# A change to a kernel

A Trainium2 kernel in raw Bass. Each change is traced through the code before it is run; then its result is given, and at the end why.

## The inputs

From the reference program:

~~~python
D_MODEL = 1024
BATCH = 1
SEQ = 256
DEPTH = 2
A_HEADS = 4
A_DK = 64
A_DV = 64
B_HEADS = 8
B_GROUPS = 2
B_HPG = B_HEADS // B_GROUPS
B_DH = 64
C_HEADS = 4
C_DH = 64
MIX_WIDTH = A_HEADS * A_DV + B_HEADS * B_DH + C_HEADS * C_DH
D_FF = 4 * D_MODEL
ROPE_THETA = 500000.0
ROT_DIM = B_DH // 4
EPS = 1e-6
NEG_BIG = -1e30
POS_BIG = 1e30
TINY = 1e-30
HGRN_CHUNK = 64
CMP_BLOCK = 32
CMP_STRIDE = 16
CMP_HIDDEN = 128
SEL_BLOCK = 64
SEL_TOPK = 16
WINDOW = 512
NSA_QBLOCK = 64
FOX_QBLOCK = 128
IN_SPLIT = (
    A_HEADS * A_DK, A_HEADS * A_DK, A_HEADS * A_DV, A_HEADS * A_DV,
    B_HEADS * B_DH,
    B_GROUPS * B_DH, B_GROUPS * B_DH,
    B_GROUPS * B_DH, B_GROUPS * B_DH,
    B_GROUPS * B_DH, B_GROUPS * B_DH,
    3 * B_HEADS,
    C_HEADS * C_DH, C_HEADS * C_DH, C_HEADS * C_DH, C_HEADS,
)
IN_WIDTH = sum(IN_SPLIT)
CTX_LEN = 256
GRID_W = 64
HALF = 0.5
D_FF_2 = 2816
N_ADA = 9
CONV_CH = 384
CONV_K = 31
N_HEADS = 8
Q_LORA = 384
KV_LORA = 256
QK_NOPE = 64
def setup_inputs(seed=0):
    out = dict(first_inputs(seed))
    for name, value in second_inputs(seed + 1).items():
        if name != "x":
            out[name + "_2"] = value
    return out
def setup_inputs(seed=0):
    import zlib
    import numpy as np
    out = dict(_drawn_inputs(seed))
    spreads = {}
    factors = {'norm1_g': 2.701,
     'hgrn_lb_logits': 4.128,
     'hgrn_onorm_g': 7.458,
     'nsa_qn_g': 8.0,
     'nsa_kn_g': 8.0,
     'nsa_cmp_pos': 8.0,
     'fox_qn_g': 8.0,
     'fox_kn_g': 8.0,
     'fox_fb': 54.104,
     'ctx_2': 8.0,
     'c_ctx_2': 3.484,
     'b_ada_2': 5.036,
     'g_ffn1_2': 8.0,
     'g_mix_2': 8.0,
     'b_dw_2': 63.257,
     'ln_g_conv_2': 64.0,
     'ln_b_conv_2': 64.0,
     'b_pw_conv_2': 50.68,
     'g_qnorm_2': 8.0,
     'w_uq_2': 4.855,
     'g_kvnorm_2': 8.0,
     'b_fourier_2': 57.067,
     'b_bgate_2': 41.358,
     'g_ffn2_2': 8.0,
     'g_final_2': 7.745}
    for name, (base, spread) in spreads.items():
        noise = np.random.default_rng([zlib.crc32(name.encode()), seed]).standard_normal(out[name].shape)
        drawn = base * np.exp(spread * noise) if base else spread * noise
        out[name] = jnp.asarray(drawn.astype(out[name].dtype))
    for name, factor in factors.items():
        out[name] = (out[name] * factor).astype(out[name].dtype)
    return out
~~~

## The kernel

This version passes the check below. Parts that the changes do not touch are left out, as marked.

~~~python
from contextlib import ExitStack
import itertools
import numpy as np
import concourse.bass as bass
from concourse import mybir
F32 = mybir.dt.float32
U32 = mybir.dt.uint32
F32R = mybir.dt.float32r
ALU = mybir.AluOpType
ACT = mybir.ActivationFunctionType
AX_X = mybir.AxisListType.X
P = 128
D = 1024
# ... lines 14 to 33 left out
QH = 8
# ... lines 35 to 37 left out
ATTN_SCALE = float(QK) ** -0.5
G4 = 4
# ... lines 40 to 46 stand in the diff
class Segment:
    def __init__(self, pattern, chunk, times, at):
        self.pattern, self.chunk, self.times, self.at = pattern, chunk, times, at
class Group:
    def __init__(self, m, at, i, per):
        self.m, self.at, self.i, self.per = m, at, i, per
class Unit:
    def __init__(self, kind, tt, h=0, g=0, j=0, first=False, last=False):
        self.kind, self.tt, self.h, self.g, self.j = kind, tt, h, g, j
        self.first, self.last = first, last
SLOTS = 4
SLOT_TILES = 8
# ... lines 59 to 62 left out
ADA_CHUNKS = tuple(sum(t) for t in ADA_TICKS)
# ... lines 64 to 66 left out
ADA_FROM = [0] + list(itertools.accumulate(ADA_QUADS))
# ... lines 68 to 72 left out
ROWS_AT = {"ffn1": sum(ADA_CHUNKS) - ROW_TILES}
ROWS_AT["ffn1_out"] = ROWS_AT["ffn1"] + FF2
# ... lines 75 to 80 stand in the diff
    for l in range(DEPTH):
        order += [("in_t", l, 18, (8,), (0,)), ("in_a", l, 7, (8, 8), ()), ("cmp", l, 1, (8,), ()),
                  ("ada", l, ADA_CHUNKS[l], (8,), ()), ("wo", l, 8, (8,), (0,)),
                  ("up", l, FF1, (8,), (0,)), ("down", l, 8, (8,) * 4, (0, 1, 2, 3))]
    for l in range(DEPTH):
        rows = (8,) if l == 0 else ()
        order += [("ffn1", l, FF2, (8, 8) + rows, (0, 1)), ("ffn1_out", l, 8, (8, 8, 6) + rows, (0, 1, 2)),
                  ("conv_in", l, CT, (8, 8), (0, 1)), ("lat_in", l, 10, (8,), (0,)),
                  ("uq", l, QH, (3,), ()), ("uk", l, QH, (2,), ()), ("uv", l, 1, (8,), ()),
                  ("mrg_conv", l, 8, (3, 8), (1,)), ("mrg_four", l, 8, (4, 8), (1,)), ("mrg_mla", l, 8, (4, 8), (1,)),
                  ("mix_out", l, 8, (8,), (0,)), ("ffn2", l, FF2, (8, 8) + rows, (0, 1)),
# ... lines 92 to 98 stand in the diff
            group += n
    return plan
PLAN = stream_plan()
def period(chunks):
    return next(n for n in range(2, 2 * SLOTS + 1, 2) if n * chunks % SLOTS == 0)
def segments():
    out, seen, pos = [], {}, 0
    for lin in PLAN.values():
        pattern = lin.tiles if len(set(lin.tiles)) > 1 else lin.tiles[:1]
# ... lines 108 to 124 left out
    at, out = 0, {}
# ... lines 126 to 129 left out
CONST_SETS = [columns(c) for c in (CONST_ALL, CONST_1, CONST_2)]
# ... lines 131 to 208 left out
        for name, (at, n) in at_of.items():
# ... lines 210 to 243 left out
        for name, (at, n) in at_of.items():
# ... lines 245 to 248 left out
def tiles(w):
# ... lines 250 to 258 left out
def pack_stream(a):
# ... lines 260 to 284 left out
        for which in range(2):
# ... lines 286 to 295 left out
    def feed_forward(l, name):
        up = zip(tiles(a[f"w1_{name}_2"][l]), tiles(a[f"w3_{name}_2"][l]))
# ... lines 298 to 333 left out
class Semaphores:
    def __init__(self, sem):
# ... lines 336 to 397 left out
        self.crow = sem("crow")
# ... lines 399 to 423 left out
        self.ada_t = sem("ada_t")
# ... lines 425 to 431 stand in the diff
        self.split_normed = sem("split_normed")
# ... lines 433 to 438 left out
def kernel_program(nc, streams, consts, params, x_cm, ctx_cm, out_cm, blocks=(1, 2)):
    with ExitStack() as stack:
        free = [-(-nc.sbuf_base // 32) * 32]
        def sb(name, shape, dt=F32):
            at = free[0]
            free[0] += -(-4 * int(np.prod(shape[1:])) // 32) * 32
            assert free[0] <= nc.sbuf_usable_end, name
# ... lines 446 to 454 stand in the diff
        hid = sb("hid", [P, FF2 * 2 * T])
        hid_at = free[0] - 4 * FF2 * 2 * T
        work_at = free[0]
        work = sb("work", [P, 14336])
        up_hi = nc.alloc_sbuf_tensor_at("up_hi", [P, FF1, T], F32R, offset=hid_at)
        up_lo = nc.alloc_sbuf_tensor_at("up_lo", [P, FF1, T], F32R, offset=work_at + 4 * 4608)
        hid_hi = nc.alloc_sbuf_tensor_at("hid_hi", [P, FF2, 2 * T], F32R, offset=hid_at)
        hid_lo_a = nc.alloc_sbuf_tensor_at("hid_lo_a", [P, FF2 - 2, 2 * T], F32R, offset=work_at + 4 * 4096)
        hid_lo_b = nc.alloc_sbuf_tensor_at("hid_lo_b", [P, 2, 2 * T], F32R, offset=work_at + 4 * 2048)
# ... lines 464 to 467 left out
        crow = con12[:, CONST_SETS[2][1]:CONST_SETS[2][1] + 2 * D]
# ... lines 469 to 471 left out
        conds = sb("conds", [P, D])
        small = sb("small", [P, 404])
        sq = work[:, 4096:8192].rearrange("p (m t) -> p m t", t=2 * T)
        bank = [stack.enter_context(nc.psum_tensor(f"bank{b}", [P, 512], F32)) for b in range(8)]
# ... lines 476 to 553 left out
        landed = [sem(f"landed{s}") for s in range(SLOTS)]
        used = [sem(f"used{s}") for s in range(SLOTS)]
        drained = [sem(f"drained{p}") for p in range(2)]
        s = Semaphores(sem)
        def turns(eng, lin, tail=0):
# ... lines 559 to 586 left out
        def slot_of(lin, g, c):
            return (lin.chunk + g.at * lin.cpg + c) % SLOTS
        def turn_of(lin, g, c):
            return (lin.chunk + g.at * lin.cpg + c) // SLOTS + g.i * (g.per * lin.cpg // SLOTS)
        def wait_weights(pe, lin, g, c):
            pe.wait_ge(landed[slot_of(lin, g, c)], (turn_of(lin, g, c) + 1) * 16)
        def split_number(lin, g, j):
            return lin.split0 + g.at * len(lin.split) + j + g.i * (g.per * len(lin.split))
        def split_high(act, lin, g, j):
# ... lines 596 to 608 stand in the diff
        def second_of(lin):
# ... lines 610 to 671 stand in the diff
            return lambda k: hn_lo[:, k, 0:w]
        def parity(lin, g):
            return (lin.group + g.at) % 2
        def wait_banks(pe, lin, g):
            before = (lin.group + g.at) // 2 + g.i * (g.per // 2)
            if not (isinstance(before, int) and before == 0):
                pe.wait_ge(drained[parity(lin, g)], before)
        def wait_products(eng, lin, g):
            c = lin.own - 1
            eng.wait_ge(used[slot_of(lin, g, c)], turn_of(lin, g, c) + 1)
        def wait_drained(eng, lin, m):
            n = lin.group + m
            eng.wait_ge(drained[n % 2], n // 2 + 1)
        def wait_all_drained(eng, lin):
            for m in range(max(lin.n - 2, 0), lin.n):
                wait_drained(eng, lin, m)
# ... lines 688 to 694 left out
        def ada_chunk(m):
            l = int(m >= ADA_CHUNKS[0])
            chunk = PLAN["ada", l].chunk + m - ADA_CHUNKS[0] * l
# ... lines 698 to 711 left out
        def ada_pe(pe, l, t):
            for m in ada_started(l, t):
                h = [m < 4 * n for n in ADA_FROM[1:]].index(True)
                q, c = m // 4 - ADA_FROM[h], m % 4
                slot, turn = ada_chunk(m)
# ... lines 717 to 720 left out
                pe.wait_ge(landed[slot], (turn + 1) * 16)
                if m == 0:
                    pe.wait_ge(s.csilu, 1)
                for i in range(2):
# ... lines 725 to 731 stand in the diff
            for h in ada_done(l, t - 1):
                slot, turn = ada_chunk(4 * ADA_FROM[h + 1] - 1)
                act.wait_ge(used[slot], turn + 1)
                if h >= 1:
                    act.wait_ge(s.ada_t, h)
                act.activation(ada_row, ada_bank(h)[:, :], ACT.Copy).then_inc(s.ada_row, 1)
        def ada_dve(dve, l, t):
            for h in ada_done(l, t - 3):
# ... lines 740 to 743 left out
                for j in range(4):
                    src = ada_bank(h)[:, n * j:n * (j + 1)]
                    last = dve.tensor_tensor(to[:, j, :, :], src.rearrange("p (q c) -> p q c", c=2),
                                             bias[:, j, :].unsqueeze(2).broadcast_to([P, ADA_QUADS[h], 2]), ALU.add)
                last.then_inc(s.ada_out, 1)
        def row_dot(dve, lin, g, c, to):
# ... lines 750 to 758 stand in the diff
            bias = param("bada")[:, 72 * l + first:72 * l + last]
            dve.tensor_tensor(to, to, bias.unsqueeze(2).broadcast_to([P, last - first, 2]), ALU.add)
        def row_gate(dve, l):
            dve.drain()
            row_bias(dve, l, ROWS_AT["ffn2_out"], ROW_TILES)
            dve.drain()
            gate_rows = mods[:, l, 2 * ROWS_AT["ffn2_out"]:2 * ROW_TILES]
# ... lines 766 to 780 left out
        def norm_act(act, n, lin=None, before=None):
            w = norm_width(n)
# ... lines 783 to 791 stand in the diff
                act.activation(lnb[:, t], mean_bank(c), ACT.Ln, bias=eps_col)
                act.drain()
                act.activation(rstd[:, t], lnb[:, t], ACT.Exp, scale=-0.5).then_inc(s.rstd, 1)
            if n < 2 * DEPTH:
                for k in range(KT):
                    act.wait_ge(s.norm_value, KT * n + k + 1)
                    act.activation(hn_hi[:, k, 0:w], sq[:, k, 0:w], ACT.Copy).then_inc(s.norm_hi, 1)
            elif is_split(n):
# ... lines 800 to 821 left out
        def norm_low(dve, n, k):
# ... lines 823 to 825 left out
            for c in range(w // T):
                t = slice(c * T, (c + 1) * T)
                last = dve.scalar_tensor_tensor(out=hn_lo[:, k, t], in0=sq[:, k, t],
# ... lines 829 to 859 left out
        def unit_scores(pe, x):
# ... lines 861 to 870 left out
            for hh in range(2):
                rows = slice(hh * DH, hh * DH + DH)
                dst = half_scores(x, hh)[:, 0:x.keys]
# ... lines 874 to 878 left out
            for hh in range(2):
                dst = half_scores(x, hh)[:, 0:x.keys]
# ... lines 881 to 926 left out
        def unit_max(dve, x):
# ... lines 928 to 930 left out
            if x.kind == "cmp":
                dst = c_sm[:, 0:heads_n].rearrange("p (h k) -> p h k", h=QH)
# ... lines 933 to 998 left out
        def unit_copy(act, x):
            act.wait_ge(s.att_t, x.u + 1)
            if x.kind == "cmp":
                act.activation(c_pt[0:heads_n, x.tt, :], bank[6][0:heads_n, 0:P], ACT.Copy).then_inc(s.att_c, 1)
# ... lines 1003 to 1006 left out
            act.activation(pt[:, x.v % 2, 0:n], bank[6][:, 0:n], ACT.Copy).then_inc(s.att_c, 1)
        def unit_out(act, x):
# ... lines 1009 to 1012 left out
            act.activation(mixt[:, m, x.tt * P:(x.tt + 1) * P], bank[7][:, 0:P],
                           ACT.Copy).then_inc(s.att_o, 1)
# ... lines 1015 to 1059 left out
        def hg_out_pe(pe, l):
            pe.wait_ge(s.hg_sc, (l + 1) * HG_STEPS)
            for kt in range(2):
                for hh in range(2):
                    rows, c0 = slice(hh * DH, hh * DH + DH), 128 + (2 * kt + hh) * DH
                    for tt in range(TT):
                        dst = bank[6][rows, kt * T + tt * P:kt * T + (tt + 1) * P]
# ... lines 1067 to 1091 left out
        def hg_scan_dve(dve, l):
            wait_drained(dve, PLAN["in_t", l], 3)
# ... lines 1094 to 1121 left out
        def hg_decay_dve(dve, l, n):
# ... lines 1123 to 1125 left out
            if n == FAR:
                kl, ql = [t.rearrange("p (k h t) -> p k h t", k=2, h=2)[:, :, i, :] for t, i in ((kc, 0), (q8, 1))]
                eh = ee.rearrange("p (k h t) -> p k h t", k=2, h=2)
                dst = qk.rearrange("p (k h t) -> p k h t", k=2, h=2)
# ... lines 1130 to 1188 left out
        def mix_high(act, l, part):
            rows = MIX_PARTS[part]
            act.activation(hn_hi[:, rows, 0:T], mixt[:, rows, :], ACT.Copy).then_inc(s.mix_hi, 1)
# ... lines 1192 to 1196 left out
        def input_product(pe, lin, g, c, dst, norm, w):
# ... lines 1198 to 1200 left out
            split_product(pe, lin, g, c, dst, wait_part, normed_hi(w), normed_lo(w))
        def first_pair(pe, lin, n, w):
            at = [(Group(0, 0, 0, period(lin.cpg)), 0), second_of(lin)]
            dst = [bank[2 * parity(lin, at[0][0])][:, 0:w]]
            if at[1][0].m:
                dst.append(bank[2 * parity(lin, at[1][0])][:, 0:w])
                wait_banks(pe, lin, at[1][0])
# ... lines 1208 to 1233 stand in the diff
                if isinstance(g.m, int) and g.m < 2:
                    if g.m == 0:
                        first_pair(pe, lin, norm, w)
                    continue
# ... lines 1238 to 1241 left out
        def hidden_product(pe, lin, g, before, w):
            for c in range(lin.own):
                row = 8 * c
                split_product(pe, lin, g, c, bank[2 * parity(lin, g)][:, 0:w],
                              lambda part, k: pe.wait_ge(s.hid_lo, before + row + k + 1),
                              lambda k: hid_hi[:, row + k, 0:w], lambda k: hid_low(row + k)[:, 0:w],
                              start=(c == 0), stop=(c == lin.own - 1))
        def compress_pe(pe, l, m, lin, g, c):
            which, part = divmod(m, 4)
            slot = slot_of(lin, g, c)
# ... lines 1252 to 1254 left out
                    pe.wait_ge(s.ada_out, 2 * l)
            wait_weights(pe, lin, g, c)
# ... lines 1257 to 1263 stand in the diff
            pe.wait_ge(s.cmp_row, 2 * l + which + 1)
            pe.matmul(bank[1 + 2 * which][:, P:P + 2 * N_CMP], cmp_row[:, which, :], const(1, "fold_cmp"),
                      start=True, stop=True).then_inc(s.cmp_fold, 1)
        def block1_pe(pe, l):
            norm_pe(pe, 2 * l)
            lin = PLAN["in_t", l]
            for m in range(lin.n):
                g = Group(m, m, 0, period(1))
# ... lines 1272 to 1280 left out
            for m in range(lin.n):
                g = Group(m, m, 0, period(2))
# ... lines 1283 to 1285 left out
                    pe.wait_ge(s.norm_value, KT * 2 * l + KT)
                for tt in range(TT):
# ... lines 1288 to 1294 stand in the diff
                for u in HEAD_SQUARES[m]:
                    if u == 0:
# ... lines 1297 to 1356 left out
        def compress_row(act, l, which, lin, g, c):
            slot = slot_of(lin, g, c)
            act.wait_ge(used[slot], turn_of(lin, g, c) + 1)
            act.activation(cmp_row[:, which, :], bank[1 + 2 * which][:, 0:P], ACT.Copy).then_inc(s.cmp_row, 1)
        def block1_act(act, l):
# ... lines 1362 to 1370 left out
            for m in range(lin.n + 1):
                if m < lin.n:
                    splits_ahead(split_high, act, lin, Group(m, m, 0, period(1)))
                if m:
                    prev = Group(m - 1, m - 1, 0, period(1))
                    wait_products(act, lin, prev)
                    act.activation(proj[:, prev.m, :], bank[2 * parity(lin, prev)][:, 0:T],
                                   ACT.Copy).then_inc(drained[parity(lin, prev)], 1)
# ... lines 1379 to 1383 left out
            for m in range(lin.n):
                g = Group(m, m, 0, period(2))
                wait_products(act, lin, g)
                act.activation(vtok[:, :, m * P:(m + 1) * P],
                               bank[2 * parity(lin, g)][:, 0:T].rearrange("p (t c) -> p t c", t=TT),
                               ACT.Copy).then_inc(drained[parity(lin, g)], 1)
# ... lines 1390 to 1440 left out
            if l == DEPTH - 1 and 2 in blocks:
# ... lines 1442 to 1444 left out
                act.dma_start(crow, params[3]).then_inc(s.crow_in, 16)
            lin = PLAN["up", l]
            for g, prev in turns_behind(act, lin):
                if g is not None:
                    splits_ahead(split_high, act, lin, g, PLAN["down", l])
                if prev is not None:
# ... lines 1451 to 1454 left out
                    if not (isinstance(prev.m, int) and prev.m < 2):
                        act.wait_ge(s.up_lo, prev.m + (FF1 * l - 1))
                    act.activation(tmp3[:, q, 0:T], tmp2[:, q, 0:T], ACT.Square).then_inc(s.up_v, 1)
            lin = PLAN["down", l]
            for g in turns(act, lin, tail=2):
                splits_ahead(split_high, act, lin, g, after_down(l))
        def after_down(l):
# ... lines 1462 to 1471 stand in the diff
            for k in range(KT):
                dve.scalar_tensor_tensor(out=sq[:, k, 0:T], in0=res[:, k, 0:T], scalar=gain[:, k:k + 1],
                                         in1=rstd[:, 0:T], op0=ALU.mult, op1=ALU.mult).then_inc(s.norm_value, 1)
            for k in range(KT):
                dve.wait_ge(s.norm_hi, KT * n + k + 1)
                dve.tensor_tensor(hn_lo[:, k, 0:T], sq[:, k, 0:T], hn_hi[:, k, 0:T].bitcast(F32),
# ... lines 1478 to 1487 left out
        def add_to_residual(dve, lin, following, context=False, looped=True):
# ... lines 1489 to 1541 left out
        def block1_dve(dve, l):
# ... lines 1543 to 1570 left out
            for j in range(10):
                last = dve.scalar_tensor_tensor(out=qkn[:, j, :], in0=proj[:, 4 + j, :], scalar=qkg[:, j:j + 1],
# ... lines 1573 to 1637 left out
        def block1_pool(pool, l):
# ... lines 1639 to 1647 left out
            for w in range(2):
                wait_drained(pool, PLAN["in_t", l], 14 + w)
                for g in range(2):
                    rows = slice(g * DH, g * DH + DH)
                    for h in range(2):
                        src = proj[rows, 14 + w, 16 * h:16 * h + 16 * N_CMP].rearrange("p (n l) -> p l n", l=16)
                        add = pos[rows, w, 16 * h:16 * h + 16].unsqueeze(2).broadcast_to([DH, 16, N_CMP])
                        last = pool.tensor_tensor(bc[rows, w, 16 * h:16 * h + 16, g, :], src, add, ALU.add)
# ... lines 1656 to 1728 left out
        def latent_copy(act, x):
            act.wait_ge(s.att_t, x.u + 1)
            act.wait_ge(s.att_v, x.v - 1)
            act.activation(pt[:, x.u % 2, :], bank[6][:, :], ACT.Copy).then_inc(s.att_c, 1)
        def latent_out(act, x):
            act.wait_ge(s.att_v, x.v + 1)
            rows = slice((x.h % 2) * DH, (x.h % 2) * DH + DH) if x.heads == 1 else slice(0, P)
            act.activation(att[rows, x.h // 2, x.tt * P:(x.tt + 1) * P], bank[7][rows, 0:P],
                           ACT.Copy).then_inc(s.att_o, 1)
# ... lines 1738 to 1745 left out
                dve.tensor_scalar(mod[:, GATE[i], :, :], mod[:, GATE[i], :, :], 0.5, None, ALU.mult)
            dve.drain()
# ... lines 1748 to 1754 stand in the diff
                    if k == 0:
                        dve.wait_ge(s.rstd, streams_before(n) + c + 1)
                    last = dve.scalar_tensor_tensor(out=sq[:, k, t], in0=res[:, k, t], scalar=gs[:, which, k, c:c + 1],
# ... lines 1758 to 1761 left out
        def gated_add(dve, l, lin, which, w, following, w_next):
# ... lines 1763 to 1766 left out
            for g in turns(dve, lin, tail=2):
# ... lines 1768 to 1772 left out
                if is_last(g):
                    for c in range(w // T):
                        t = slice(c * T, (c + 1) * T)
                        last = dve.scalar_tensor_tensor(out=res[:, g.m, t], in0=bank[2 * parity(lin, g)][:, t],
# ... lines 1777 to 1783 left out
                for c in range(w // T):
                    t = slice(c * T, (c + 1) * T)
                    last = dve.scalar_tensor_tensor(out=res[:, g.m, t], in0=bank[2 * parity(lin, g)][:, t],
# ... lines 1787 to 1818 left out
        def ffn_act(act, l, which):
            n = 2 * DEPTH + 3 * l + which
            lin = PLAN["ffn1" if which == 0 else "ffn2", l]
            norm_act(act, n, lin, PLAN["mix_out", l] if which else PLAN["ffn2_out", l - 1] if l else
                     PLAN["down", DEPTH - 1])
            act.preload_act_table(ACT.Silu)
            out = PLAN["ffn1_out" if which == 0 else "ffn2_out", l]
            for g, prev in turns_behind(act, lin):
                if g is not None:
                    split_ahead(split_high, act, lin, g, 1)
                if prev is not None:
                    q = parity(lin, prev)
                    act.wait_ge(used[slot_of(lin, prev, 0)], turn_of(lin, prev, 0) + 1)
                    act.activation(tmp2[:, q, 0:norm_width(n)], bank[2 * q][:, 0:norm_width(n)],
                                   ACT.Silu).then_inc(s.silu, 1)
                if g is not None:
                    split_ahead(split_high, act, lin, g, 2, out)
                    if n == 2 * DEPTH and isinstance(g.m, int) and g.m == 0:
                        act.wait_ge(s.crow_in, 16)
                        act.activation(crow, crow, ACT.Silu).then_inc(s.crow, 1)
            for g in turns(act, out, tail=2):
                splits_ahead(split_high, act, out, g, after_ffn(l, which))
        def after_ffn(l, which):
            if which == 0:
                return PLAN["conv_in", l]
            return PLAN["ffn1", l + 1] if l < DEPTH - 1 else None
        def ffn_dve(dve, l, which):
            w = norm_width(2 * DEPTH + 3 * l + which)
            gated_norm_dve(dve, l, which)
            lin = PLAN["ffn1" if which == 0 else "ffn2", l]
            before = FF2 * (2 * l + which // 2)
            out = PLAN["ffn1_out" if which == 0 else "ffn2_out", l]
            for g, prev in turns_behind(dve, lin):
                if g is not None:
                    split_ahead(split_low, dve, lin, g, 1)
                if prev is not None:
                    wait_products(dve, lin, prev)
                    dve.wait_ge(s.silu, prev.m + (before + 1))
                    q = parity(lin, prev)
                    dve.tensor_tensor(tmp3[:, q, 0:w], bank[2 * q + 1][:, 0:w], tmp2[:, q, 0:w],
# ... lines 1859 to 1862 left out
                    low = hid_low(prev.m) if isinstance(prev.m, int) else hid_lo_a[:, prev.m, :]
                    dve.tensor_tensor(low[:, 0:w], tmp3[:, q, 0:w], hid_hi[:, prev.m, 0:w].bitcast(F32),
                                      ALU.subtract).then_inc(s.hid_lo, 1)
                if g is not None:
                    split_ahead(split_low, dve, lin, g, 2, out)
                    if l == 0:
                        if which == 0 and isinstance(g.m, int) and g.m == 0:
                            dve.wait_ge(s.crow, 1)
# ... lines 1871 to 1886 left out
        def fourier_pe(pe, l):
            wait_all_drained(pe, PLAN["lat_in", l])
# ... lines 1889 to 1906 left out
        def fourier_act(act, l):
            for u, stage, a, tt, gp in fourier_steps(l):
                act.wait_ge(s.f_mm, u + 1)
                b = bank[4 + u % 2]
                if stage == 1:
                    act.activation(f1[:, a, tt, 2 * gp:2 * gp + 2, :], b[:, :].rearrange("p (g c) -> p g c", g=2),
                                   ACT.Copy).then_inc(s.f_sb, 1)
                else:
                    act.activation(four[:, a, 0:seqs(l) * T], b[:, 0:seqs(l) * T], ACT.Copy).then_inc(s.f_sb, 1)
        BRANCHES = (("mrg_conv", 3, 0), ("mrg_four", 4, 16), ("mrg_mla", 4, 8))
        def branch_pe(pe, l, b, g):
# ... lines 1918 to 1920 left out
            src = (cvo, four, att)[b]
            wait_banks(pe, lin, g)
# ... lines 1923 to 1929 stand in the diff
        def after_branch(l, b):
            return PLAN[BRANCHES[b + 1][0] if b < 2 else "mix_out", l]
        def branch_act(act, l, b, g):
# ... lines 1933 to 1936 left out
            splits_ahead(split_high, act, lin, g, after_branch(l, b))
# ... lines 1938 to 1940 left out
        def branch_dve(dve, l, b, g):
# ... lines 1942 to 1950 left out
            dst = mrg[:, g.m, 0:w] if b == 0 else tmp4[q][:, 0:w]
# ... lines 1952 to 1968 left out
        def block2_pe(pe, l):
# ... lines 1970 to 1997 left out
            for g in turns(pe, lin):
# ... lines 1999 to 2005 stand in the diff
            for k in range(CT):
# ... lines 2007 to 2010 left out
            for m in range(lin.n):
                g = Group(m, m, 0, lin.n)
# ... lines 2013 to 2019 stand in the diff
                    u = ROT_AFTER[m]
# ... lines 2021 to 2029 left out
            for g in turns(pe, lin):
                wait_weights(pe, lin, g, 0)
                for tt in range(4):
                    if tt < 2:
# ... lines 2034 to 2040 stand in the diff
                mm.then_inc(used[slot_of(lin, g, 0)], 1)
# ... lines 2042 to 2067 left out
        def block2_act(act, l):
# ... lines 2069 to 2080 left out
            for g in range(lin.n):
# ... lines 2082 to 2085 left out
                act.activation(z[:, g.m, 0:wg], bank[2 * parity(lin, g)][:, 0:wg],
                               ACT.Copy).then_inc(drained[parity(lin, g)], 1)
# ... lines 2088 to 2102 left out
            for g in turns(act, lin):
                wait_products(act, lin, g)
                act.activation(q2[:, g.m, 0:w], bank[2 * parity(lin, g)][:, 0:w],
                               ACT.Copy).then_inc(drained[parity(lin, g)], 1)
# ... lines 2107 to 2116 left out
            for g in turns(act, lin):
                for tt in range(4):
# ... lines 2119 to 2122 left out
                    act.activation(v2[:, tt, :], bank[4 + tt][:, :], ACT.Copy).then_inc(s.v_done, 1)
# ... lines 2124 to 2139 left out
        def block2_dve(dve, l):
# ... lines 2141 to 2155 left out
            for k in range(CONV_K):
                for m in range(CT):
                    src = cvp[:, m, 0:seqs(l), k:k + T]
                    dst = both(cvo[:, m, :], w)
# ... lines 2160 to 2162 left out
                    else:
                        last = dve.scalar_tensor_tensor(out=dst, in0=src, scalar=taps[:, m, k:k + 1], in1=dst,
# ... lines 2165 to 2175 left out
            for k in range(2):
                last = dve.scalar_tensor_tensor(out=z[:, k, :], in0=z[:, k, :], scalar=param(f"gkv@@{l}")[:, k:k + 1],
# ... lines 2178 to 2180 left out
            for k in range(CT):
                last = dve.tensor_tensor(cvo[:, k, 0:w], cvo[:, k, 0:w], bank[4][:, 0:w], ALU.subtract)
# ... lines 2183 to 2190 left out
            for k in range(CT):
                last = dve.scalar_tensor_tensor(out=cvo[:, k, 0:w], in0=cvo[:, k, 0:w],
# ... lines 2193 to 2197 left out
            for m in range(lin.n):
# ... lines 2199 to 2206 left out
                dst = q2[:, 2 * u:2 * u + 2, 0:T]
# ... lines 2208 to 2212 left out
                dve.tensor_tensor(dst, dst, t3, ALU.add).then_inc(s.q_done, 1)
# ... lines 2214 to 2227 left out
        def pad_pool(pool, l):
            wait_all_drained(pool, PLAN["ffn1_out", l])
# ... lines 2230 to 2234 left out
        def _(sp):
            sp.dma_start(res[:, 0:KT // 2, 0:T], x_cm[:, 0:KT // 2, :]).then_inc(s.x_in, 16)
            for seg in SEGMENTS:
# ... lines 2238 to 2241 left out
                times = min(seg.times, (limit - seg.chunk) // n_pat)
                def load(k, at, i):
                    for c, w in enumerate(seg.pattern):
                        chunk = seg.chunk + at * n_pat + c
                        slot, turn = chunk % SLOTS, chunk // SLOTS + i * (per * n_pat // SLOTS)
                        if not (isinstance(turn, int) and turn == 0):
                            sp.wait_ge(used[slot], turn)
                        if isinstance(chunk, int) and chunk == 0:
                            sp.wait_ge(s.x_in, 16)
# ... lines 2251 to 2257 stand in the diff
                end = times // per
                if end - first // per >= 2:
                    with sp.Fori(first // per, end) as i:
# ... lines 2261 to 2267 left out
            for k in range(0, KT, 4):
                sp.wait_ge(s.final, k + 2)
                sp.dma_start(out_cm[:, k:k + 2, :], sq[:, k:k + 2, 0:T]).then_inc(s.stored, 16)
            sp.wait_ge(s.stored, 32)
            sp.wait_ge(s.stored2, 32)
# ... lines 2273 to 2325 left out
        def _(pool):
            pool.wait_ge(s.consts, 32)
            for l in range(DEPTH):
                block1_pool(pool, l)
            if 2 in blocks:
# ... lines 2331 to 2336 stand in the diff
    import numpy as _np
    import concourse.bacc as _bacc
# ... lines 2339 to 2346 left out
    streams = {w: given(f"weights_{w}", v) for w, v in pack_stream(a).items()}
# ... lines 2348 to 2355 left out
~~~

## The check

Each version is built for the chip and then run in the instruction-level simulator with its race detector on. The run must end, and the outputs must be finite and agree with the reference within bounds. A version can fail by a data race, a semaphore race, a deadlock, NaN or inf, wrong values, a read of memory that it has not written, or a refusal by the build. The simulator fills memory that was never written with NaN and refuses most reads of bytes that still belong to an earlier tile.

## Change 1, to the kernel above

~~~diff
--- before.py
+++ after.py
@@ -40,7 +40,8 @@
 COL_GROUP = 32
 COL_GROUPS = 4
 class Product:
-    def __init__(self, chunk, group, n, tiles, split, split0, own):
+    def __init__(self, chunk, group, n, tiles, split, split0, own, early, shift):
+        self.early, self.shift = early, shift
         self.chunk, self.group, self.n, self.tiles, self.cpg = chunk, group, n, tiles, len(tiles)
         self.split, self.split0, self.own = split, split0, own
         self.both_early = (tiles[:2] == (8, 8) and split == (0, 1)) or (tiles == (8,) and split == (0,) and n > 10)
@@ -75,6 +76,9 @@
 ROWS_AT["ffn2"] = ROWS_AT["ffn1_out"] + KT
 ROWS_AT["ffn2_out"] = ROWS_AT["ffn2"] + FF2
 assert ROWS_AT["ffn2_out"] + KT == ROW_TILES
+AHEAD = {"in_t": (3, 1), "up": (3, 1), "down": (2, 1), ("ffn1", 0): (2, 0), ("ffn2", 0): (2, 0), ("conv_in", 0): (2, 0),
+         ("ffn1", 1): (2, 1), ("ffn1_out", 1): (2, 1), ("conv_in", 1): (3, 0), ("ffn2", 1): (3, 1),
+         ("ffn2_out", 1): (2, 1)}
 def stream_plan():
     plan, chunk, group, split0 = {}, 0, 0, 0
     order = []
@@ -92,7 +96,8 @@
                   ("ffn2_out", l, 8, (8, 8, 6) + rows, (0, 1, 2))]
     for name, l, n, tiles, split in order:
         own = {"in_a": 1, "ffn1": 2, "ffn1_out": 3, "ffn2": 2, "ffn2_out": 3}.get(name, len(tiles))
-        plan[name, l] = Product(chunk, group, n, tiles, split, split0, own)
+        early, shift = AHEAD.get((name, l), AHEAD.get(name, (1, 0)))
+        plan[name, l] = Product(chunk, group, n, tiles, split, split0, own, early, shift)
         chunk += n * len(tiles)
         split0 += n * len(split)
         if name not in ("cmp", "ada", "uv"):
@@ -425,7 +430,6 @@
         self.ada_out = sem("ada_out")
         self.w_hi = sem("w_hi")
         self.w_lo = sem("w_lo")
-        self.lo_used = sem("lo_used")
         self.norm_value = sem("norm_value")
         self.norm_hi = sem("norm_hi")
         self.hid_lo = sem("hid_lo")
@@ -446,9 +450,11 @@
             return nc.alloc_sbuf_tensor_at(name, shape, dt, offset=at)
         def sem(name):
             return stack.enter_context(nc.semaphore(name))
-        ring = sb("ring", [P, SLOTS, SLOT_TILES * P])
-        w_hi = sb("w_hi", [P, 2, SLOT_TILES * P], F32R)
-        w_lo = sb("w_lo", [P, 2, SLOT_TILES * P], F32R)
+        ring_at = free[0]
+        ring = [sb(f"ring{n}", [P, SLOT_TILES * P]) for n in range(SLOTS)]
+        w_lo = [nc.alloc_sbuf_tensor_at(f"w_lo{n}", [P, SLOT_TILES * P], F32R, offset=ring_at + 4 * SLOT_TILES * P * n)
+                for n in range(SLOTS)]
+        w_hi = sb("w_hi", [P, SLOTS, SLOT_TILES * P], F32R)
         res = sb("res", [P, KT, 2 * T])
         hn_hi = sb("hn_hi", [P, KT, 2 * T], F32R)
         hn_lo = sb("hn_lo", [P, KT, 2 * T], F32R)
@@ -596,13 +602,10 @@
             n_split = len(lin.split)
             at = Group(g.m, g.at + j // n_split, g.i, g.per)
             c = lin.split[j % n_split]
-            slot, number = slot_of(lin, at, c), split_number(lin, g, j)
-            even = (lin.split0 + g.at * n_split + j) % 2
+            slot = slot_of(lin, at, c)
             wait_weights(act, lin, at, c)
-            if not (isinstance(number, int) and number < 2):
-                act.wait_ge(s.lo_used, number)
             w = lin.tiles[c] * P
-            act.activation(w_hi[:, even, 0:w], ring[:, slot, 0:w], ACT.Copy).then_inc(s.w_hi, 1)
+            act.activation(w_hi[:, slot, 0:w], ring[slot][:, 0:w], ACT.Copy).then_inc(s.w_hi, 1)
         def wait_last(eng, lin):
             chunk = lin.chunk + (lin.n - 1) * lin.cpg + lin.own - 1
             eng.wait_ge(used[chunk % SLOTS], chunk // SLOTS + 1)
@@ -610,62 +613,53 @@
             if len(lin.split) > 1:
                 return Group(0, 0, 0, period(lin.cpg)), lin.split[1]
             return Group(1, 1, 0, period(lin.cpg)), lin.split[0]
-        def second_split_high(act, lin):
-            g, c = second_of(lin)
-            even = (lin.split0 + 1) % 2
-            wait_weights(act, lin, g, c)
-            w = lin.tiles[c] * P
-            act.activation(w_hi[:, even, 0:w], ring[:, slot_of(lin, g, c), 0:w], ACT.Copy).then_inc(s.w_hi, 1)
+        def early_splits(split, eng, lin):
+            for j in range(1, lin.early):
+                split(eng, lin, Group(0, 0, 0, period(lin.cpg)), j)
         def split_low(eng, lin, g, j):
             n_split = len(lin.split)
             at = Group(g.m, g.at + j // n_split, g.i, g.per)
             c = lin.split[j % n_split]
             slot = slot_of(lin, at, c)
-            even = (lin.split0 + g.at * n_split + j) % 2
             number = split_number(lin, g, j)
             eng.wait_ge(s.w_hi, number + 1)
             w = lin.tiles[c] * P
-            eng.tensor_tensor(w_lo[:, even, 0:w], ring[:, slot, 0:w], w_hi[:, even, 0:w].bitcast(F32),
+            eng.tensor_tensor(w_lo[slot][:, 0:w], ring[slot][:, 0:w], w_hi[:, slot, 0:w].bitcast(F32),
                               ALU.subtract).then_inc(s.w_lo, 1)
         def first_split(split, eng, lin):
             split(eng, lin, Group(0, 0, 0, period(lin.cpg)), 0)
         def splits_ahead(split, eng, lin, g, following=None):
-            n_split = len(lin.split)
-            for j in range(1, n_split + 1):
-                if lin.both_early and isinstance(g.m, int) and g.m == 0 and j == 1:
-                    continue
-                if not isinstance(g.m, int) or g.m * n_split + j < lin.n * n_split:
-                    split(eng, lin, g, j)
-            if following is not None and isinstance(g.m, int) and g.m == lin.n - 1:
-                first_split(split, eng, following)
+            for j in range(1, len(lin.split) + 1):
+                split_ahead(split, eng, lin, g, j, following)
         def split_ahead(split, eng, lin, g, j, following=None):
             n_split = len(lin.split)
-            if lin.both_early and isinstance(g.m, int) and g.m == 0 and j == 1:
+            j += lin.shift
+            if not isinstance(g.m, int):
+                split(eng, lin, g, j)
                 return
-            if not isinstance(g.m, int) or g.m * n_split + j < lin.n * n_split:
-                split(eng, lin, g, j)
-            elif j == n_split:
-                first_split(split, eng, following)
+            at = g.m * n_split + j - lin.n * n_split
+            if at < 0:
+                if g.m * n_split + j >= lin.early:
+                    split(eng, lin, g, j)
+            elif following is not None and (at == 0 or at == 1 and not following.both_early and following.shift):
+                split(eng, following, Group(0, 0, 0, period(following.cpg)), at)
         def wait_split(pe, lin, g, c):
             pe.wait_ge(s.w_lo, split_number(lin, g, lin.split.index(c)) + 1)
         def split_product(pe, lin, g, c, dst, wait_part, x_hi, x_lo, start=True, stop=True, order=None):
             wait_split(pe, lin, g, c)
-            number = lin.split0 + g.at * len(lin.split) + lin.split.index(c)
+            slot = slot_of(lin, g, c)
             order = order or range(lin.tiles[c])
             for k in order:
                 if g.at == 0:
                     wait_part(0, k)
-                mm = pe.matmul(dst, w_lo[:, number % 2, k * P:(k + 1) * P], x_hi(k),
-                               start=(start and k == order[0]), stop=False)
-                if k == order[0]:
-                    mm.then_inc(s.lo_used, 1)
+                pe.matmul(dst, w_lo[slot][:, k * P:(k + 1) * P], x_hi(k), start=(start and k == order[0]), stop=False)
             for k in order:
-                high = w_hi[:, number % 2, k * P:(k + 1) * P]
+                high = w_hi[:, slot, k * P:(k + 1) * P]
                 pe.matmul(dst, high, x_hi(k), start=False, stop=False)
                 if g.at == 0:
                     wait_part(1, k)
                 mm = pe.matmul(dst, high, x_lo(k), start=False, stop=(stop and k == order[-1]))
-            mm.then_inc(used[slot_of(lin, g, c)], 1)
+            mm.then_inc(used[slot], 1)
         def normed_hi(w):
             return lambda k: hn_hi[:, k, 0:w]
         def normed_lo(w):
@@ -725,7 +719,7 @@
                     k = 2 * c + i
                     rows = slice(k % COL_GROUPS * COL_GROUP, (k % COL_GROUPS + 1) * COL_GROUP)
                     mm = pe.matmul(ada_bank(h)[rows, :], cs[:, k, COND_AT - 2 * q:COND_W - 2 * q],
-                                   ring[:, slot, i * 4 * P:(i + 1) * 4 * P], start=(q == 0 and k < COL_GROUPS),
+                                   ring[slot][:, i * 4 * P:(i + 1) * 4 * P], start=(q == 0 and k < COL_GROUPS),
                                    stop=(q == ADA_QUADS[h] - 1 and k >= COL_GROUPS))
                 mm.then_inc(used[slot], 1)
         def ada_act(act, l, t):
@@ -750,9 +744,9 @@
             slot = slot_of(lin, g, c)
             dve.drain()
             wait_weights(dve, lin, g, c)
-            dve.scalar_tensor_tensor(out=conds[:, :], in0=ring[:, slot, :], scalar=1.0, in1=crow[:, 0:D],
+            dve.scalar_tensor_tensor(out=conds[:, :], in0=ring[slot][:, :], scalar=1.0, in1=crow[:, 0:D],
                                      op0=ALU.mult, op1=ALU.mult, accum_out=to[:, 0:1])
-            dve.scalar_tensor_tensor(out=ring[:, slot, :], in0=ring[:, slot, :], scalar=1.0, in1=crow[:, D:2 * D],
+            dve.scalar_tensor_tensor(out=ring[slot][:, :], in0=ring[slot][:, :], scalar=1.0, in1=crow[:, D:2 * D],
                                      op0=ALU.mult, op1=ALU.mult, accum_out=to[:, 1:2]).then_inc(used[slot], 1)
         def row_bias(dve, l, first, last):
             to = mods[:, l, 2 * first:2 * last].rearrange("p (m c) -> p m c", c=2)
@@ -783,9 +777,9 @@
             if n:
                 act.preload_act_table_set(LOG_EXP)
             if lin is not None:
+                early_splits(split_high, act, lin)
                 if before is not None:
                     wait_last(act, before)
-                second_split_high(act, lin)
             for c in range(w // T):
                 t = slice(c * T, (c + 1) * T)
                 act.wait_ge(s.mean_sq, streams_before(n) + c + 1)
@@ -1208,26 +1202,22 @@
             else:
                 dst.append(bank[2 * parity(lin, at[0][0]) + 1][:, 0:w])
             wait_banks(pe, lin, at[0][0])
-            even = [(lin.split0 + c) % 2 for c in range(2)]
+            slot = [slot_of(lin, *at[c]) for c in range(2)]
             for c in range(2):
                 pe.wait_ge(s.w_lo, lin.split0 + c + 1)
             for k in range(KT):
                 pe.wait_ge(s.norm_hi, KT * n + k + 1)
                 for c in range(2):
-                    mm = pe.matmul(dst[c], w_lo[:, even[c], k * P:(k + 1) * P], hn_hi[:, k, 0:w],
-                                   start=(k == 0), stop=False)
-                    if k == 0 and c == 0:
-                        mm.then_inc(s.lo_used, 1)
-                    pe.matmul(dst[c], w_hi[:, even[c], k * P:(k + 1) * P], hn_hi[:, k, 0:w], start=False, stop=False)
+                    pe.matmul(dst[c], w_lo[slot[c]][:, k * P:(k + 1) * P], hn_hi[:, k, 0:w],
+                              start=(k == 0), stop=False)
+                    pe.matmul(dst[c], w_hi[:, slot[c], k * P:(k + 1) * P], hn_hi[:, k, 0:w], start=False, stop=False)
             for c in range(2):
                 for k in range(KT):
                     if c == 0:
                         pe.wait_ge(s.split_normed, KT * n + k + 1)
-                    mm = pe.matmul(dst[c], w_hi[:, even[c], k * P:(k + 1) * P], hn_lo[:, k, 0:w],
+                    mm = pe.matmul(dst[c], w_hi[:, slot[c], k * P:(k + 1) * P], hn_lo[:, k, 0:w],
                                    start=False, stop=(k == KT - 1))
-                    if k == 0 and c == 1:
-                        mm.then_inc(s.lo_used, 1)
-                mm.then_inc(used[slot_of(lin, *at[c])], 1)
+                mm.then_inc(used[slot[c]], 1)
         def dense_t(pe, lin, norm):
             w = norm_width(norm)
             for g in turns(pe, lin):
@@ -1257,7 +1247,7 @@
             for i in range(8):
                 rows = slice(i % COL_GROUPS * COL_GROUP, (i % COL_GROUPS + 1) * COL_GROUP)
                 mm = pe.matmul(bank[1 + 2 * which][rows, 0:P], bc_wide[:, which, 8 * part + i, :],
-                               ring[:, slot, i * P:(i + 1) * P],
+                               ring[slot][:, i * P:(i + 1) * P],
                                start=(part == 0 and i < COL_GROUPS), stop=(part == 3 and i >= COL_GROUPS))
             mm.then_inc(used[slot], 1)
         def compress_fold(pe, l, which):
@@ -1288,7 +1278,7 @@
                     q = slice(tt * P, (tt + 1) * P)
                     for k in range(KT):
                         mm = pe.matmul(bank[2 * parity(lin, g)][:, q], sq[:, k, q],
-                                       ring[:, slot_of(lin, g, 0), k * P:(k + 1) * P],
+                                       ring[slot_of(lin, g, 0)][:, k * P:(k + 1) * P],
                                        start=(k == 0), stop=(k == KT - 1))
                 mm.then_inc(used[slot_of(lin, g, 0)], 1)
                 compress_pe(pe, l, m, lin, g, 1)
@@ -1462,10 +1452,8 @@
             if l < DEPTH - 1:
                 return PLAN["in_t", l + 1]
             return PLAN["ffn1", 0] if 2 in blocks else None
-        def second_split_low(dve, lin):
-            split_low(dve, lin, Group(0, 0, 0, period(lin.cpg)), 1)
         def norm1_dve(dve, n, gain):
-            second_split_low(dve, PLAN["up" if n % 2 else "in_t", n // 2])
+            early_splits(split_low, dve, PLAN["up" if n % 2 else "in_t", n // 2])
             if n == 0:
                 dve.wait_ge(s.consts, 32)
             dve.wait_ge(s.rstd, streams_before(n) + 1)
@@ -1748,7 +1736,7 @@
         def gated_norm_dve(dve, l, which):
             n = 2 * DEPTH + 3 * l + which
             w = norm_width(n)
-            second_split_low(dve, PLAN[("ffn1", "conv_in", "ffn2")[which], l])
+            early_splits(split_low, dve, PLAN[("ffn1", "conv_in", "ffn2")[which], l])
             for k in range(KT):
                 for c in range(w // T):
                     t = slice(c * T, (c + 1) * T)
@@ -1923,7 +1911,7 @@
             for k in range(kt):
                 if k == 0:
                     wait_weights(pe, lin, g, 0)
-                mm = pe.matmul(bank[2 * parity(lin, g)][:, 0:w], ring[:, slot_of(lin, g, 0), k * P:(k + 1) * P],
+                mm = pe.matmul(bank[2 * parity(lin, g)][:, 0:w], ring[slot_of(lin, g, 0)][:, k * P:(k + 1) * P],
                                src[:, k, 0:w], start=(k == 0), stop=(k == kt - 1))
             mm.then_inc(used[slot_of(lin, g, 0)], 1)
             input_product(pe, lin, g, 1, bank[2 * parity(lin, g) + 1][:, 0:w], 2 * DEPTH + 3 * l + 1, w)
@@ -1999,7 +1987,7 @@
                 wait_banks(pe, lin, g)
                 wait_weights(pe, lin, g, 0)
                 for k in range(3):
-                    mm = pe.matmul(bank[2 * parity(lin, g)][:, 0:w], ring[:, slot_of(lin, g, 0), k * P:(k + 1) * P],
+                    mm = pe.matmul(bank[2 * parity(lin, g)][:, 0:w], ring[slot_of(lin, g, 0)][:, k * P:(k + 1) * P],
                                    z[:, 3 + k, 0:w], start=(k == 0), stop=(k == 2))
                 mm.then_inc(used[slot_of(lin, g, 0)], 1)
             pe.wait_ge(s.ln_sq, l + 1)
@@ -2013,7 +2001,7 @@
                 wait_banks(pe, lin, g)
                 wait_weights(pe, lin, g, 0)
                 for k in range(2):
-                    mm = pe.matmul(bank[2 * parity(lin, g)][:, :], ring[:, slot_of(lin, g, 0), k * P:(k + 1) * P],
+                    mm = pe.matmul(bank[2 * parity(lin, g)][:, :], ring[slot_of(lin, g, 0)][:, k * P:(k + 1) * P],
                                    z[:, k, :], start=(k == 0), stop=(k == 1))
                 mm.then_inc(used[slot_of(lin, g, 0)], 1)
                 if m in ROT_AFTER:
@@ -2034,7 +2022,7 @@
                         pe.wait_ge(s.q_done, 4 * l + tt + 3)
                     for k in range(2):
                         mm = pe.matmul(bank[4 + tt][:, :], z[:, k, tt * P:(tt + 1) * P],
-                                       ring[:, slot_of(lin, g, 0), k * 4 * P:(k + 1) * 4 * P],
+                                       ring[slot_of(lin, g, 0)][:, k * 4 * P:(k + 1) * 4 * P],
                                        start=(k == 0), stop=(k == 1))
                     if tt < 3:
                         mm.then_inc(s.uv_mm, 1)
@@ -2251,7 +2239,7 @@
                         if isinstance(chunk, int) and chunk == 2:
                             sp.wait_ge(s.x_in2, 16)
                         number = k * seg.pattern.count(w) + (seg.at.get(w, 0) + seg.pattern[:c].count(w))
-                        sp.dma_start(ring[:, slot, 0:w * P], streams[w][number]).then_inc(landed[slot], 16)
+                        sp.dma_start(ring[slot][:, 0:w * P], streams[w][number]).then_inc(landed[slot], 16)
                 first = per if seg.chunk < SLOTS else 0
                 for k in range(min(first, times)):
                     load(k, k, 0)
@@ -2331,6 +2319,7 @@
                 for l in range(DEPTH):
                     pad_pool(pool, l)
                     if seqs(l) > 1:
+                        pool.wait_ge(s.w_lo, PLAN["lat_in", l].split0)
                         for g in turns(pool, PLAN["lat_in", l]):
                             split_low(pool, PLAN["lat_in", l], g, 0)
 def kernel(**inputs):
~~~

### Trace

1. Inventory of the diff.
 - `Product` gains `early, shift`, filled from the new table `AHEAD`. The semaphore `lo_used` goes.
 - `ring` becomes four tensors. `w_lo[n]` aliases `ring[n]` in F32R, and `w_hi` grows to four slots.
 - `split_high` and `split_low` index by ring slot. `early_splits` replaces `second_split_high` and `second_split_low`, and moves before `wait_last` in `norm_act`.
 - `splits_ahead` now calls `split_ahead`, which adds `lin.shift` and may split index 0 or 1 of `following`.
 - `split_product` and `first_pair` read by slot, with no `lo_used` increments.
 - `ada_pe`, `row_dot`, `compress_pe`, `block1_pe`, `branch_pe`, the block 2 products and the loads only rename `ring[:, slot, ...]` to `ring[slot][...]`.
 - Pool gains `wait_ge(s.w_lo, PLAN["lat_in", l].split0)`.

2. Space. Old: ring 4 x 4096 bytes, w_hi 8192, w_lo 8192, which is 32768. New: ring 16384, w_hi 16384, which is 32768. There is no growth, and each `sb` size is a multiple of 32, so `ring_at + 4096*n` matches ring n exactly.

3. Is the in-place low part safe? DVE waits `s.w_hi >= number + 1`, so ACT has finished reading `ring[slot]` for that index. DVE then reads and writes the same addresses elementwise in F32 and F32R, at equal steps. PE waits `s.w_lo`. The next load waits `used[slot]`, which is incremented by the last matmul of the chunk. The Trainium skill's tensor engine page says matmuls start and complete in program order, so the earlier `w_lo` reads are covered too.

4. Does losing `lo_used` leave `w_hi` open? ACT writes `w_hi[:, slot]` only after `wait_weights`. That load waited for `used[slot]`, which the last `w_hi` reader increments. In `first_pair` chunk c increments `used[slot[c]]` after its last `hn_lo` product, after all `w_lo` reads. The slot cycle closes this.

5. Pool's new wait. Both DVE and Pool increment `s.w_lo`. With `w_lo >= split0`, all earlier DVE increments precede Pool's first. The next DVE split is `mrg_conv`, more than four chunks after `lat_in`, so its landing implies that PE consumed `lat_in`. That is ordered.

6. Index coverage for block 1.
 - `in_t` has n=18, early 3, shift 1. Index 0 comes from `first_split` at layer 0 and from the predecessor at layer 1, 1 and 2 from `early_splits`. At m=0 j becomes 2, which is below 3 and skipped; m=1 splits 3, m=15 splits 17, and m=16 and 17 have no `following`. Complete.
 - `wo` at m=7 gives at=0, so `up` index 0 is split; `early_splits` adds 1 and 2; m=1 gives 3 and m=29 gives 31. At m=30, at=0 gives `down` index 0. At m=31, at=1, `down.both_early` is false and its shift is 1, so `down` index 1 is split.
 - `down` at m=0 runs j=2..5 and splits 2,3,4,5. At m=7 it splits 30 and 31, then at=0. At at=1 `in_t.both_early` is true and nothing is split, which `early_splits` makes up.
 These agree, provided the omitted `turns` helpers hand over integer tails.

7. Index coverage for `ffn1`, l=0: FF2 = 22, two splits, shift 0. At m=21, j=1 gives 43 and j=2 gives at=0 with `following=out`, so `ffn1_out` index 0 is split. Complete.

8. Index coverage for `ffn1`, l=1: `("ffn1", 1): (2, 1)`. `ffn_act` is printed whole and makes two separate calls: `split_ahead(split_high, act, lin, g, 1)` and `split_ahead(split_high, act, lin, g, 2, out)`. The first passes no `following`.
 - m=0: indices 2 and 3. m=10: 22 and 23. m=20: 42 and 43.
 - m=21, first call: j=2, 42 + 2 - 44 = 0, so at=0, but `following is not None` is false. Nothing is split.
 - m=21, second call: j=3, at=1. `ffn1_out` at l=1 has split (0,1,2), so `both_early` is false, and its shift is 1, so index 1 is split.
 Could m=21 be symbolic? The former `elif j == n_split` needed an integer there, so it is an integer.
 Does anything else split index 0 of `("ffn1_out", 1)`? The following loop at m=0 runs j=2,3,4. `early_splits` starts at 1 and is called only in norms. Nothing on ACT does it. The printed DVE calls have the same shape.

9. Effect, writing S for `ffn1_out`'s split0 at l=1. ACT has made S increments of `w_hi`. Index 1 makes S+1. DVE's index 1 waits for S+2, which ACT's index 2 supplies; chunk 2 can land because its slot was freed by chunk 0 of group 21. DVE then writes index 1, and `w_lo` becomes S+1.
 PE at group 0, c=0 waits `w_lo >= S+1` and passes. It reads `w_lo[slot]` and `w_hi[:, slot]` of chunk 0. That `w_lo` is the raw ring data that SP's DMA wrote, and nobody has waited on `landed[slot]` for this turn: ACT waited on chunks 1 and 2, whose semaphores differ. The Trainium skill's DMA page says DMA completion is not FIFO per issuing engine. Between the DMA write and the PE read of one slot there is no wait on that slot's `landed`. The `w_hi` there is also an older chunk's high part, so the product would be wrong as well.

10. Does a hang come before that read? ACT's index 2 follows its final Silu, which needs group 21's products. Their splits 42 and 43 were done at m=20, and the bank of group 19 was drained by DVE in that same turn. So PE reaches the read.
 Later, `conv_in` at l=1 has early 3. DVE's index 2 needs the increment of ACT's index 3, which ACT issues only after its norm, and DVE is stuck before producing `norm_value`. A deadlock there is very likely, though the ACT lines of that norm are left out. In any case the counts stay short. It comes after that read.

11. `ffn2` at l=1, (3,1), repeats the same omission for `ffn2_out`.

12. Weighing. The missed split of `("ffn1_out", 1)` index 0 is certain on every schedule. Its first consequence should be PE reading a ring slot unordered with its DMA. A deadlock a norm later ranks second, in case the detector treats one queue's DMAs as ordered; wrong values rank third. The forecast is a data race.

Verdict before the run: it fails with a data race (chance of passing: 4 in 100).

### Result

The version read memory that it had not written, or went out of bounds.

~~~text
RuntimeError: Attempt to read data for sbuf tensor w_lo3_56 (id: 13) accessed memory that's potentially conflicting with
  - ring3_52 (line 450, 
~~~

## Trying a fix

Step 8 found this fault: index 0 of `("ffn1_out", 1)` is never split. The message, cut after `line 450,`, fits: the product reads `w_lo3` while its bytes still belong to `ring3`'s load. That chunk likely falls in slot 3. Step 11 names its twin in `ffn2`.

~~~diff
--- before.py
+++ after.py
@@ -1814,5 +1814,5 @@
             for g, prev in turns_behind(act, lin):
                 if g is not None:
-                    split_ahead(split_high, act, lin, g, 1)
+                    split_ahead(split_high, act, lin, g, 1, out)
                 if prev is not None:
                     q = parity(lin, prev)
@@ -1839,5 +1839,5 @@
             for g, prev in turns_behind(dve, lin):
                 if g is not None:
-                    split_ahead(split_low, dve, lin, g, 1)
+                    split_ahead(split_low, dve, lin, g, 1, out)
                 if prev is not None:
                     wait_products(dve, lin, prev)
~~~

At layer 1, `m=21` now splits index 0 in the first call and index 1 in the second, on both engines, so the counts are whole again. The first call waits for a load that needs only group 20's product, whose splits were made at `m=19`, so no cycle appears. At layer 0 that call reaches only index 43 and is unchanged. The remaining risk is a slip in left-out layer 1 lines, chiefly around `conv_in` and the last products. Chance of passing: 82 in 100.

The patched version passed the check.

The run confirms that passing `out` at both printed calls cures the fault under the check; the patched version was not run on a chip. ACT and DVE now make the missing split, with only the waits that a split itself holds, and the slots, aliases and `AHEAD` shifts stay. The one pair of edits also serves `ffn2` before `ffn2_out`, which no run tested alone. Slot 3 rested partly on left-out lines. No other printed place needs mending.

## Why change 1 failed

The deciding rule comes from the check's own text: most reads are refused while the bytes still belong to an earlier tile. `ring[n]` and `w_lo[n]` are two tensors at one address, so each turn whose chunk is read through `w_lo[slot]` needs DVE's or Pool's `eng.tensor_tensor(w_lo[slot]...)` between the load and the product.

Before the change, the `elif j == n_split` call made this split, and `w_lo` had its own storage. A chip would multiply raw weights as the low part and use a stale `w_hi`, and later counts stay one short: harm by the code, not run.

The trace in hindsight. Step 8 found the cause and step 11 its twin. Step 9 followed it to the right read and even wrote that "That `w_lo` is the raw ring data that SP's DMA wrote". It then asked only whether `landed` ordered that read, and step 12 ranked a race first. It never asked under which name the bytes were last written, although step 1 had recorded that `w_lo[n]` aliases `ring[n]`. The refusal needs only that the load wrote the bytes before the read, not that the two overlap. The run did not report a race.

Step 3 asked whether the in-place write was safe but not who owns the bytes when it is absent. The counts in steps 6 to 8 recount correctly. The deadlock in step 10 was not run; the patched version lacks its cause, the missing increment.

To carry over. When a change aliases two tensors and lets a helper take an index shift, run the last trip of every call site, including those that omit `following`. For a skipped write, check under which name the bytes were last written before ranking a race.
